# A change to a kernel

A Trainium2 kernel in Tile. Each change is traced through the code before it is run; then its result is given, and at the end why.

## The inputs

From the reference program:

~~~python
D_MODEL = 1024
BATCH = 1
SEQ = 256
DEPTH = 2
N_MIXERS = 4
D_FF = 2816
MEM_LEN = 256
X_HEADS = 4
X_HEAD_DIM = 128
X_WIDTH = X_HEADS * X_HEAD_DIM
POOL_WINDOWS = (2, 4, 8, 16)
POOL_GROUPS = len(POOL_WINDOWS)
POOL_GROUP_DIM = D_MODEL // POOL_GROUPS
DIFF_HEAD_DIM = 64
DIFF_HEADS = D_MODEL // (2 * DIFF_HEAD_DIM)
DIFF_QK = DIFF_HEADS * 2 * DIFF_HEAD_DIM
DIFF_V = DIFF_HEADS * 2 * DIFF_HEAD_DIM
Q_BLOCK = 128
MLSTM_HEADS = 4
MLSTM_HEAD_DIM = D_MODEL // MLSTM_HEADS
MLSTM_CONV = 4
MLSTM_CHUNK = 64
GLA_HEADS = 4
GLA_KEY_DIM = D_MODEL // 2 // GLA_HEADS
GLA_VALUE_DIM = D_MODEL // GLA_HEADS
GLA_GATE_RANK = 16
GLA_TAU = 16.0
GLA_CHUNK = 64
NORM_EPS = 1e-6
SUBLN_EPS = 1e-5
POOL_IN = D_MODEL + X_WIDTH
DIFF_IN = 2 * DIFF_QK + DIFF_V + X_WIDTH
MLSTM_IN = 4 * D_MODEL + 2 * MLSTM_HEADS + X_WIDTH
GLA_IN = 2 * GLA_HEADS * GLA_KEY_DIM + 2 * D_MODEL + GLA_GATE_RANK + X_WIDTH
MIX_OUT = D_MODEL + X_WIDTH
DEPTH_2 = 1
N_MEM = 256
NEG_INF = -1e30
def setup_inputs(seed=0):
    out = dict(first_inputs(seed))
    for name, value in second_inputs(seed + 1).items():
        if name != "x":
            out[name + "_2"] = value
    return out
def setup_inputs(seed=0):
    import zlib
    import numpy as np
    out = dict(_drawn_inputs(seed))
    spreads = {}
    factors = {'mem_norm_g': 5.274, 'diff_norm_g': 3.784}
    for name, (base, spread) in spreads.items():
        noise = np.random.default_rng([zlib.crc32(name.encode()), seed]).standard_normal(out[name].shape)
        drawn = base * np.exp(spread * noise) if base else spread * noise
        out[name] = __import__('jax').numpy.asarray(drawn.astype(out[name].dtype))
    for name, factor in factors.items():
        out[name] = (out[name] * factor).astype(out[name].dtype)
    return out
~~~

## The kernel

This version passes the check below. Parts that the changes do not touch are left out, as marked.

~~~python
import heapq
import math
from contextlib import ExitStack
import numpy as np
import concourse.bass as bass
import concourse.bacc as _bacc
import concourse.tile as _tile
from concourse import mybir
from concourse.bass_utils import run_bass_kernel_spmd as _run
F32 = mybir.dt.float32
FR = mybir.dt.float32r
AF = mybir.ActivationFunctionType
OP = mybir.AluOpType
AX = mybir.AxisListType
P = 128
D = 1024
S = 256
DFF = 2816
NF = DFF // P
EPS = 1e-6
SUB_EPS = 1e-5
LAM_INIT = 0.8 - 0.6 * math.exp(-0.3 * 1)
TOK = (slice(0, 128), slice(128, 256))
BOTH = slice(0, 256)
class Operand:
    def __init__(self, slots, per=2):
        self.slots, self.per = slots, per
        self.done = set()
    def get(self, k, h, cols):
        return self.slots[k // self.per][:, k % self.per, h, cols]
    def both(self, k):
        return self.slots[k // self.per][:, k % self.per].rearrange("p h n -> p (h n)")
    def mark(self, ks, ts=(0, 1)):
        self.done.update((k, t) for k in ks for t in ts)
    def has(self, ks, ts=(0, 1)):
        return all((k, t) in self.done for k in ks for t in ts)
class Entries:
    def __init__(self, op):
        self.op = op
    def __setitem__(self, k, slot):
        self.op.slots[k // 2] = slot
        self.op.mark((k, k + 1))
def stream_order():
    def ffn(i, tail, head=HEAD):
        seq, done = [], 0
        for f in range(NF):
            seq.append((f"up{i}", f))
            while f >= head and done < NF // 2 - tail and 2 * done + 3 <= f:
                seq.append((f"down{i}", done))
                done += 1
        return seq + [(f"down{i}", j) for j in range(done, NF // 2)]
    run = lambda name, *idx: [(name, i) for i in idx]
    out = ffn(0, TAIL)
    out += run("kv0", 0, 1, 2, 3) + run("pool_w_in", 4, 5, 0, 1, 2, 3) + run("pool_w_group", 0)
    out += run("pool_w_out", 4, 5, 0, 1, 2, 3)
    out += run("kv1", 0) + ffn(1, TAIL) + run("kv1", 1) + ffn(2, TAIL)
    out += run("kv1", 2, 3) + run("diff_w_in", 8, 9, 10, 11, 12, 13, 0, 4, 1, 5, 2, 6, 3, 7)
    out += run("diff_w_out", 4, 5, 0, 1, 2, 3)
    out += ffn(3, TAIL, 4)
    out += run("w_in", 6, 7, 0, 1, 2, 3, 8, 9, 4, 5, 10, 11) + run("w_out", 0, 1, 2, 3)
    out += run("w_ckv", 0, 1, 2, 3) + run("w_cq", 0, 1, 2, 3) + run("w_ckv", 4, 5, 6, 7) + run("w_co", 0, 1, 2, 3)
    out += ffn(4, TAIL, 4)
    return out
HEAD = 2
TAIL = 3
LEAD = 4
DIFF_DELAY = 8.0
SEG = ((0, slice(0, 128)), (1, slice(128, 384)))
class Net:
    def __init__(self, ctx, tc, A, out):
        self.tc, self.nc, self.A, self.out = tc, tc.nc, A, out
        pool = lambda name, bufs, **kw: ctx.enter_context(tc.tile_pool(name=name, bufs=bufs, **kw))
        self.const = pool("const", 1)
        self.raws = pool("raws", 3)
        self.wsp = pool("wsp", 2 * LEAD)
        self.act = pool("act", 18)
        self.rows = pool("rows", 4)
# ... lines 78 to 81 left out
        self.clock = 0.0
        self.pending, self.seq, self.polling = [], 0, False
        self.order = stream_order()
        self.ready, self.n_load, self.n_raw, self.n_used = [], 0, 0, 0
        self.raw_tiles = []
    def defer(self, dt, fn):
        self.seq += 1
        heapq.heappush(self.pending, (self.clock + dt, self.seq, fn))
    def tick(self, us):
        self.clock += us
        if self.polling:
            return
        self.polling = True
        while self.pending and self.pending[0][0] <= self.clock:
            heapq.heappop(self.pending)[2]()
        self.polling = False
    def until(self, cond):
        polling, self.polling = self.polling, True
        while not cond():
            heapq.heappop(self.pending)[2]()
        self.polling = polling
    def aslot(self, shape=(P, 2, 2, 256)):
        return self.act.tile(list(shape), FR, name="aslot", tag="act")
    def operand(self, n):
        return Operand([self.aslot() for _ in range(n // 2)])
    def row(self, shape=(P, D)):
        return self.rows.tile(list(shape), F32, name="row", tag="row")
    def hrow(self, shape):
        return self.hrows.tile(list(shape), F32, name="hrow", tag="hrow")
    def sm(self, n):
        return self.small.tile([P, n], F32, name="sm", tag="sm")
    def bank(self):
        return self.pmm.tile([P, 512], F32, name="mm", tag="mm")
    def abank(self):
        return self.pacc.tile([P, 512], F32, name="acc", tag="acc")
    def advance(self, want):
        while self.n_load < min(want, len(self.order)):
            while self.n_raw < min(self.n_load + 3, len(self.order)):
                name, idx = self.order[self.n_raw]
                raw = self.raws.tile([P, 2048], F32, name="raw")
                self.nc.sync.dma_start(raw, self.A[name][idx])
                self.raw_tiles.append(raw)
                self.n_raw += 1
            raw = self.raw_tiles.pop(0)
            halves = []
            for i in range(2):
                src = raw[:, i * 1024:(i + 1) * 1024]
                wh = self.wsp.tile([P, 1024], FR, name="wh")
                wl = self.wsp.tile([P, 1024], FR, name="wl")
                self.nc.scalar.activation(wh, src, AF.Copy)
                self.nc.vector.tensor_tensor(wl, src, wh.bitcast(F32), op=OP.subtract)
                halves.append((wh, wl))
            self.ready.append(halves)
            self.n_load += 1
    def load(self, name, idx):
        assert self.order[self.n_used] == (name, idx), (self.order[self.n_used], name, idx)
        self.n_used += 1
        self.advance(self.n_used)
        return self.ready.pop(0)
    def mms(self, jobs, opened=False):
        n = len(jobs)
        for i, (ps, l, r) in enumerate(jobs):
            self.nc.tensor.matmul(ps, l, r, start=(i == 0 and not opened), stop=(i == n - 1), skip_group_check=True)
            self.tick(max(0.107, ps.shape[-1] / 2400.0))
    @staticmethod
    def three(ps, lh, ll, rh, rl):
        return [(ps, lh, rh), (ps, lh, rl), (ps, ll, rh)]
    def ws(self, halves, x, combined=True):
        self.until(lambda: x.has(range(8)))
        out = []
        for m in range(2):
            ps = self.bank()
            jobs = []
            for k in range(8):
                wh, wl = halves[k // 4]
                c = slice((k % 4) * 256 + m * 128, (k % 4) * 256 + m * 128 + 128)
                jobs += [(ps, wh[:, c], x.both(k)), (ps[:, 256:512], wl[:, c], x.get(k, 0, BOTH))]
            self.mms(jobs)
            out.append(self.combine(ps) if combined else ps)
        return out
    def combine(self, ps, dst=None):
        t = self.hrow([P, 256]) if dst is None else dst
        self.nc.scalar.copy(t, ps[:, 256:512])
        self.nc.vector.tensor_tensor(t, ps[:, 0:256], t, op=OP.add)
        return t
    def rows_proj(self, name, i0, x, sink):
        hv = [self.load(name, i0), self.load(name, i0 + 1)]
        for t in range(2):
            self.until(lambda: x.has(range(8), (t,)))
            ps = self.bank()
            jobs = []
            for k in range(8):
                wh, wl = hv[k // 4][(k % 4) // 2]
                c = slice((k % 2) * 512, (k % 2) * 512 + 512)
                jobs += self.three(ps, x.get(k, 0, TOK[t]), x.get(k, 1, TOK[t]), wh[:, c], wl[:, c])
            self.mms(jobs)
            sink(ps, t)
    def down(self, accs, halves, x, j, t, last):
        ks = (2 * j, 2 * j + 1)
        self.until(lambda: x.has(ks, (t,)))
        jobs = []
        for i, k in enumerate(ks):
            wh, wl = halves[i]
            xh, xl = x.get(k, 0, TOK[t]), x.get(k, 1, TOK[t])
            jobs += [(n, l, w) for l, w in ((xh, wh), (xh, wl), (xl, wh)) for n in range(2)]
        if last:
            jobs.sort(key=lambda job: job[0])
        for i, (n, l, w) in enumerate(jobs):
            st = (t, n) not in accs
            if st:
                accs[t, n] = self.abank()
            self.nc.tensor.matmul(accs[t, n], l, w[:, n * 512:(n + 1) * 512], start=st,
                                  stop=last and i in (5, 11), skip_group_check=True)
            self.tick(0.213)
    def split(self, src, hi, lo, scale=None):
        nc = self.nc
        if scale is None:
            nc.scalar.activation(hi, src, AF.Copy)
            nc.vector.tensor_tensor(lo, src, hi.bitcast(F32), op=OP.subtract)
        else:
            nc.scalar.activation(hi, src, AF.Copy, scale=scale)
            nc.vector.scalar_tensor_tensor(lo, src, scale, hi.bitcast(F32), op0=OP.mult, op1=OP.subtract)
    def gain(self, src):
        g = self.row()
        self.nc.sync.dma_start(g, src.partition_broadcast(P))
        return g
    def rstd(self, ms, n):
        rs = self.sm(n)
        half = self.mhalf if n == 1 else self.mhalf.to_broadcast([P, n])
        self.nc.gpsimd.tensor_tensor(rs, ms, half, op=OP.pow)
        return rs
    def meansq(self, src, junk):
        nc = self.nc
        ss = self.sm(2)
        for i in range(2):
            nc.scalar.activation(junk[i], src[i], AF.Square, scale=1.0 / 32.0, accum_out=ss[:, i:i + 1])
        ms = self.sm(1)
        nc.vector.scalar_tensor_tensor(ms, ss[:, 0:1], EPS, ss[:, 1:2], op0=OP.add, op1=OP.add)
        return self.rstd(ms, 1)
    def transpose_rows(self, y, dst, t, n, k0=0, scale=None):
        nc = self.nc
        for b in range(0, n, 4):
            ps = self.bank()
            m = min(4, n - b)
            for j in range(m):
                nc.tensor.transpose(ps[:, j * 128:(j + 1) * 128], y[:, (b + j) * 128:(b + j + 1) * 128], self.ident)
            self.tick(0.107 * m)
            for j in range(0, m, 2):
                s = dst.slots[(k0 + b + j) // 2]
                src = ps[:, j * 128:(j + 2) * 128].rearrange("p (k n) -> p k n", k=2)
                sc = scale(b + j) if callable(scale) else scale
                self.split(src, s[:, :, 0, TOK[t]], s[:, :, 1, TOK[t]], sc)
        dst.mark(range(k0, k0 + n), (t,))
    def norm_T(self, x, g, dst, t, delay=5.0):
        nc = self.nc
        y = self.row()
        yh = (y[:, 0:512], y[:, 512:1024])
        xh = (x[:, 0:512], x[:, 512:1024])
        rs = self.meansq(xh, yh)
        for i in range(2):
            nc.vector.scalar_tensor_tensor(yh[i], xh[i], rs, g[:, i * 512:(i + 1) * 512], op0=OP.mult, op1=OP.mult)
        self.defer(delay, lambda: self.transpose_rows(y, dst, t, 8))
    def resid(self, t, factor, accs):
        for n in range(2):
            c = slice(n * 512, n * 512 + 512)
            self.nc.vector.scalar_tensor_tensor(self.X[t][:, c], accs[t, n], factor, self.X[t][:, c],
                                                op0=OP.mult, op1=OP.add)
# ... lines 249 to 262 left out
    def consts(self):
        nc, c = self.nc, self.const
        self.ident = c.tile([P, P], F32, name="ident")
        nc.gpsimd.memset(self.ident, 0.0)
        nc.gpsimd.affine_select(out=self.ident, in_=self.ident, compare_op=OP.not_equal, fill=1.0, base=0,
                                pattern=[[-1, P]], channel_multiplier=1)
        self.mhalf = c.tile([P, 1], F32, name="mhalf")
        nc.gpsimd.memset(self.mhalf, -0.5)
    def late_consts(self):
        nc, c = self.nc, self.const
        self.identr = c.tile([P, P], FR, name="identr")
        nc.scalar.activation(self.identr, self.ident, AF.Copy)
        for name in ("dist", "mask"):
            raw = self.hrow([P, 384])
            nc.sync.dma_start(raw, self.A["c_" + name])
            t = c.tile([P, 384], FR, name=name)
            nc.scalar.activation(t, raw, AF.Copy)
            setattr(self, name, t)
        self.rope = c.tile([P, 2, 160], F32, name="rope")
        nc.sync.dma_start(self.rope, self.A["c_rope"])
        self.cnt = c.tile([P, 64], F32, name="cnt")
        nc.sync.dma_start(self.cnt, self.A["c_cnt"])
        self.pscale = c.tile([P, 8], F32, name="pscale")
        nc.sync.dma_start(self.pscale, self.A["pool_scale"])
        dg = c.tile([P, 1], F32, name="dg")
        nc.sync.dma_start(dg, self.A["diff_norm_g"])
        self.dgain = c.tile([P, 1], F32, name="dgain")
        nc.vector.tensor_scalar(self.dgain, dg, 1.0 - LAM_INIT, None, op0=OP.mult)
        lp = self.hrow([P, 4, 64])
        nc.sync.dma_start(lp.rearrange("p a d -> p (a d)"), self.A["diff_lambda"].partition_broadcast(P))
        pr = self.hrow([P, 2, 64])
        for i in range(2):
            nc.vector.tensor_tensor(pr[:, i], lp[:, 2 * i], lp[:, 2 * i + 1], op=OP.mult)
        self.lsum = c.tile([P, 2], F32, name="lsum")
        nc.vector.tensor_reduce(self.lsum, pr, axis=AX.X, op=OP.add)
    def lam(self):
        nc = self.nc
        ex = self.sm(2)
        nc.scalar.activation(ex, self.lsum, AF.Exp)
        self.neglam = self.const.tile([P, 1], F32, name="neglam")
        nc.vector.tensor_tensor(self.neglam, ex[:, 1:2], ex[:, 0:1], op=OP.subtract)
        nc.vector.tensor_scalar(self.neglam, self.neglam, -LAM_INIT, None, op0=OP.add)
    def mem_norm(self, src, g_src):
        dst = self.operand(8)
        g = self.gain(g_src)
        for t in range(2):
            m = self.row()
            self.nc.sync.dma_start(m, src[TOK[t]])
            self.norm_T(m, g, dst, t)
        return dst
    def proj_T(self, name, i, x, dst, k0, scale=None):
        s = self.aslot()
        for m, y in enumerate(self.ws(self.load(name, i), x)):
            self.split(y, s[:, m, 0], s[:, m, 1], scale)
        assert len(dst.slots) == k0 // 2
        dst.slots.append(s)
        dst.mark((k0, k0 + 1))
    def values(self, name, i0, blocks, x, out):
        for n, b in enumerate(blocks):
            def sink(ps, t, b=b):
                s = self.aslot([P, 2, 512])
                self.split(ps, s[:, 0], s[:, 1])
                out[t, b] = s
            self.rows_proj(name, i0 + 2 * n, x, sink)
        return out
    def ffn(self, i, x, head=HEAD):
        nc = self.nc
        up, dn = f"up{i}", f"down{i}"
        hid = Operand([])
        accs = {}
        hv = [self.load(up, f) for f in range(head)]
        for f in range(0, head, 2):
            hid.slots.append(self.aslot())
        for t in range(2):
            self.until(lambda: x.has(range(8), (t,)))
            for f0 in range(0, head, 2):
                ps = self.bank()
                jobs = []
                for f in range(2):
                    for k in range(8):
                        wh, wl = hv[f0 + f][k // 4]
                        c = slice((k % 4) * 256, (k % 4) * 256 + 256)
                        jobs += self.three(ps[:, f * 256:(f + 1) * 256], x.get(k, 0, TOK[t]), x.get(k, 1, TOK[t]),
                                           wh[:, c], wl[:, c])
                self.mms(jobs)
                g, h = self.hrow([P, 2, P]), self.hrow([P, 2, P])
                p4 = ps.rearrange("p (f a n) -> p f a n", f=2, a=2)
                nc.scalar.activation(g, p4[:, :, 0], AF.Silu)
                nc.vector.tensor_tensor(h, g, p4[:, :, 1], op=OP.mult)
                self.defer(1.5, lambda h=h, t=t, f0=f0: self.transpose_rows(h.rearrange("p f n -> p (f n)"), hid, t,
                                                                            2, f0))
        nd, done = NF // 2, 0
        for f in range(head, NF):
            ps = self.ws(self.load(up, f), x)
            if f % 2 == 0:
                hid.slots.append(self.aslot())
            g, h = self.hrow([P, 256]), self.hrow([P, 256])
            nc.scalar.activation(g, ps[0], AF.Silu)
            nc.vector.tensor_tensor(h, g, ps[1], op=OP.mult)
            s = hid.slots[f // 2]
            self.split(h, s[:, f % 2, 0], s[:, f % 2, 1])
            hid.mark((f,))
            while done < nd - TAIL and 2 * done + 3 <= f:
                hd = self.load(dn, done)
                for t in range(2):
                    self.down(accs, hd, hid, done, t, False)
                done += 1
        tv = [(j, self.load(dn, j)) for j in range(done, nd)]
        def tail(t):
            for j, h in tv:
                self.down(accs, h, hid, j, t, j == nd - 1)
        return tail, accs
    def outproj(self, name, x, order, n_tail):
        accs = {}
        head, rest = order[:len(order) - n_tail], order[len(order) - n_tail:]
        for j in head:
            hd = self.load(name, j)
            for t in range(2):
                self.down(accs, hd, x, j, t, False)
        tv = [(j, self.load(name, j)) for j in rest]
        def tail(t):
            for j, h in tv:
                self.down(accs, h, x, j, t, j == rest[-1])
        return tail, accs
    def attn(self, q, k, nk, nd, value, served, dst, d0, delay=6.0):
        nc = self.nc
        H = 4
        pT = {}
        def rest(t, p):
            for b in range(0, H, 2):
                ps = self.bank()
# ... lines 394 to 445 left out
    def pool_group(self, ps, g):
# ... lines 447 to 453 left out
        for i in range(g + 1):
            d = 1 << i
            lo = 16 - (w - 2 * d)
            nxt = self.row([P, 2, 272])
            nc.vector.tensor_tensor(nxt[:, :, lo:272], cur[:, :, lo:272], cur[:, :, lo - d:272 - d], op=OP.add)
            cur = nxt
# ... lines 460 to 462 left out
        pl = self.hrow([P, 2, 256])
        nc.vector.scalar_tensor_tensor(pl, cur[:, :, 16:272], 1.0 / w, u[:, :, 16:272], op0=OP.mult, op1=OP.subtract)
        s = self.aslot()
        self.split(pl, s[:, :, 0], s[:, :, 1])
        return s
    def pool_mixer(self, h, kT, v):
        x = Operand({})
        xq = Operand([])
        for i in range(2):
            self.proj_T("pool_w_in", 4 + i, h, xq, 2 * i, 128 ** -0.5)
        xo = Entries(x)
        self.attn(xq, kT, 1, 1, lambda m, hh, j, l: v[m, 0][:, l, hh * 128:(hh + 1) * 128], lambda: True, xo, 8)
        pooled = []
        for g in range(4):
            pooled.append(self.pool_group(self.ws(self.load("pool_w_in", g), h, False), g))
        hv = self.load("pool_w_group", 0)
        def group(g):
            s = self.aslot()
            pg = Operand([pooled[g]])
            for m in range(2):
                ps = self.bank()
                jobs = []
                for c in range(2):
                    w0 = ((g % 2) * 2 + c) * 256 + m * 128
                    wh, wl = hv[g // 2]
                    jobs += [(ps, wh[:, w0:w0 + 128], pg.both(c)),
                             (ps[:, 256:512], wl[:, w0:w0 + 128], pg.get(c, 0, BOTH))]
                self.mms(jobs)
                self.split(self.combine(ps), s[:, m, 0], s[:, m, 1], self.pscale[:, 2 * g + m:2 * g + m + 1])
            xo[2 * g] = s
        group(0)
        group(1)
        group(2)
        self.defer(4.0, lambda: group(3))
        return self.outproj("pool_w_out", x, [4, 5, 0, 1, 2, 3], 3)
    def causal_softmax(self, ps):
        nc = self.nc
        e = self.hrow([P, 384])
        nm, su, r = self.sm(2), self.sm(2), self.sm(2)
        for t, sl in SEG:
            nc.vector.tensor_reduce(nm[:, t:t + 1], ps[:, sl], axis=AX.X, op=OP.max, negate=True)
            nc.scalar.activation(e[:, sl], ps[:, sl], AF.Exp, bias=nm[:, t:t + 1], accum_out=su[:, t:t + 1])
        nc.vector.reciprocal(r, su)
        return e, r
    def head_scores(self, ps, bias, q, k, idx, c):
        rs = slice(64 * c, 64 * c + 64)
        self.mms([(ps[:, 0:384], bias[0], bias[1])])
        for t, (o0, n) in ((0, (0, 128)), (1, (128, 256))):
            qh, ql = (q.slots[idx // 2][rs, idx % 2, l, TOK[t]] for l in range(2))
            kh, kl = (k.slots[idx // 2][rs, idx % 2, l, 0:n] for l in range(2))
            self.mms(self.three(ps[:, o0:o0 + n], qh, ql, kh, kl), opened=True)
    def causal_T(self, w):
        ps = self.bank()
        for b in range(3):
            self.nc.tensor.transpose(ps[:, b * 128:(b + 1) * 128], w[:, b * 128:(b + 1) * 128], self.ident)
        self.tick(0.321)
        s = self.aslot([P, 2, 384])
        self.split(ps[:, 0:384], s[:, 0], s[:, 1])
        return s
    def head_norm(self, ob, eps):
        nc = self.nc
        o4 = ob.rearrange("p (a d) -> p a d", a=4)
        sq = self.hrow([P, 4, 128])
        nc.scalar.activation(sq, o4, AF.Square, scale=128 ** -0.5)
        ss = self.sm(4)
        nc.vector.tensor_reduce(ss, sq, axis=AX.X, op=OP.add)
        nc.vector.tensor_scalar(ss, ss, eps, None, op0=OP.add)
        rs = self.rstd(ss, 4)
        on = self.hrow([P, 4, 128])
        nc.vector.tensor_tensor(on, o4, rs[:, :, None].to_broadcast([P, 4, 128]), op=OP.mult)
        return on
    def diff_scores(self, j, q, k, v, xo):
        nc = self.nc
        rows = []
        for hh in range(2):
            h = 2 * j + hh
            slope = self.hrows.tile([P, P], FR, name="slope", tag="slope", bufs=2)
# ... lines 540 to 551 left out
            rows.append(e0)
        def rest():
            wT = [self.causal_T(w) for w in rows]
            self.defer(1.5, lambda: pv(wT))
        def pv(wT):
# ... lines 557 to 569 left out
            self.defer(4.0, lambda: fin(on))
        def fin(on):
            s = self.aslot()
            ps = self.bank()
            for a in range(4):
                nc.tensor.transpose(ps[:, a * 128:(a + 1) * 128], on[:, a], self.ident)
            self.tick(0.428)
            for t in range(2):
                self.split(ps[:, t * 256:(t + 1) * 256].rearrange("p (h n) -> p h n", h=2), s[:, :, 0, TOK[t]],
                           s[:, :, 1, TOK[t]], self.dgain)
            xo[2 * j] = s
        self.defer(DIFF_DELAY, rest)
    def diff_mixer(self, h, kT, mv):
        v = self.values("diff_w_in", 8, (0, 1), h, {})
        x = Operand({})
        xo = Entries(x)
# ... lines 586 to 596 left out
    def rotate(self, x, cos, sin, dims):
        nc = self.nc
        half = dims // 2
        v = x.rearrange("p (h d) -> p h d", d=64)[:, :, 0:dims]
        xc, xs = self.hrow([P, 8, dims]), self.hrow([P, 8, dims])
        nc.vector.tensor_tensor(xc, v, cos[:, None, :].to_broadcast([P, 8, dims]), op=OP.mult)
        nc.vector.tensor_tensor(xs, v, sin[:, None, :].to_broadcast([P, 8, dims]), op=OP.mult)
        nc.vector.tensor_tensor(v[:, :, 0:half], xc[:, :, 0:half], xs[:, :, half:dims], op=OP.add)
        nc.vector.tensor_tensor(v[:, :, half:dims], xc[:, :, half:dims], xs[:, :, 0:half], op=OP.add)
    def rope_proj(self, i0, h, cos, sin, dims, scale, delay):
        dst = self.operand(4)
        def sink(ps, t):
            y = self.hrow([P, 512])
            self.nc.scalar.copy(y, ps)
            self.rotate(y, self.rope[:, t, cos], self.rope[:, t, sin], dims)
            self.defer(delay, lambda: self.transpose_rows(y, dst, t, 4, 0, scale))
        self.rows_proj("w_in", i0, h, sink)
        return dst
    def moba_scores(self, j, q, k, v, mo):
        nc = self.nc
        rows = []
        for c in range(2):
            ps = self.abank()
            self.head_scores(ps, (self.identr, self.mask), q, k, j, c)
            e, r = self.causal_softmax(ps)
            for t, sl in SEG:
                nc.vector.tensor_scalar(e[:, sl], e[:, sl], r[:, t:t + 1], None, op0=OP.mult)
            rows.append(e)
        def rest():
            for c in range(2):
                pT = self.causal_T(rows[c])
                self.defer(1.2, lambda c=c, pT=pT: pv(c, pT))
        def pv(c, pT):
            ob = self.bank()
            vc = slice(j * 128, (j + 1) * 128)
            for kt, src, o in ((0, slice(0, 256), ob[:, 0:256]), (1, slice(256, 384), ob[:, 128:256])):
                vt = v[kt, 0]
                self.mms(self.three(o, vt[:, 0, vc], vt[:, 1, vc], pT[:, 0, src], pT[:, 1, src]), opened=kt == 1)
            rs = slice(64 * c, 64 * c + 64)
            s = mo.slots[j // 2]
            self.split(ob[rs, 0:256], s[rs, j % 2, 0], s[rs, j % 2, 1])
            self.moba_parts += 1
            if c == 1:
                mo.mark((j,))
        return rest
    def block2_mixer(self, h):
        nc = self.nc
        sl = lambda a, n: slice(a, a + n)
        x = Operand({})
        xo = Entries(x)
        rqk = self.rope_proj(6, h, sl(32, 64), sl(96, 64), 64, lambda a: 0.125 if a else None, 3.0)
        q = self.rope_proj(0, h, sl(0, 16), sl(16, 16), 16, 0.125, 2.0)
        k = self.rope_proj(2, h, sl(0, 16), sl(16, 16), 16, None, 2.0)
        self.until(lambda: rqk.has(range(4)))
        dec = self.row([P, 4, 256])
        nc.sync.dma_start(dec.rearrange("p h n -> p (h n)"), self.A["c_decay"])
        AT = []
        for hd in range(4):
            rs = slice(64 * (hd % 2), 64 * (hd % 2) + 64)
            ps = self.abank()
            for kt, c0, o in ((0, 0, ps[:, 0:256]), (1, 128, ps[:, 256:384])):
                qh, ql = (rqk.slots[0][rs, hd // 2, l, c0:256] for l in range(2))
                kh, kl = (rqk.slots[1][rs, hd // 2, l, TOK[kt]] for l in range(2))
                self.mms(self.three(o, kh, kl, qh, ql), opened=kt == 1)
            a = self.hrow([P, 384])
            nc.vector.tensor_tensor(a[:, 0:256], ps[:, 0:256], dec[:, hd], op=OP.mult)
            nc.vector.tensor_tensor(a[:, 256:384], ps[:, 256:384], dec[:, hd, 0:128], op=OP.mult)
            s = self.aslot([P, 2, 384])
            self.split(a, s[:, 0], s[:, 1])
            AT.append(s)
        mo, ro = Operand([self.aslot() for _ in range(2)]), self.operand(4)
        rv, mv, on = {}, {}, {}
        self.values("w_in", 8, (0,), h, rv)
        def ret_out(t):
            ob = self.bank()
            for hd in range(4):
                vc = slice(hd * 128, (hd + 1) * 128)
                jobs = []
                for kt in range(t + 1):
                    a = (128 * t) if kt == 0 else 256
                    jobs += self.three(ob[:, vc], AT[hd][:, 0, a:a + 128], AT[hd][:, 1, a:a + 128],
                                       rv[kt, 0][:, 0, vc], rv[kt, 0][:, 1, vc])
                self.mms(jobs, opened=hd > 0)
            on[t] = self.head_norm(ob, EPS)
        self.until(lambda: q.has(range(4)) and k.has(range(4)))
        self.moba_parts = 0
        rest = [self.moba_scores(j, q, k, mv, mo) for j in range(2)]
        self.defer(1.5, lambda: ret_out(0))
        self.defer(3.0, lambda: ret_out(1))
        self.defer(5.0, lambda: rest.append(self.moba_scores(2, q, k, mv, mo)))
        self.defer(7.0, lambda: rest.append(self.moba_scores(3, q, k, mv, mo)))
        self.values("w_in", 4, (0,), h, mv)
        self.until(lambda: len(rest) == 4)
        for j in range(4):
            self.defer(1.0 + 3.0 * j, rest[j])
        def sink_g(ps, t):
            gate = self.hrow([P, 512])
            nc.scalar.activation(gate, ps, AF.Silu)
            yf = on[t].rearrange("p h d -> p (h d)")
            nc.vector.tensor_tensor(yf, yf, gate, op=OP.mult)
            self.defer(3.0, lambda: self.transpose_rows(yf, ro, t, 4))
        self.rows_proj("w_in", 10, h, sink_g)
        y = Operand(mo.slots + ro.slots)
        y.has = lambda ks, ts=(0, 1): all((mo if kk < 4 else ro).has((kk % 4,), ts) for kk in ks)
        return self.outproj("w_out", y, [0, 1, 2, 3], 4)
    def cross(self, h, kT, mT):
        q = Operand([])
        for i in range(4):
            self.proj_T("w_cq", i, h, q, 2 * i, 256 ** -0.5)
        v = {}
        x = Operand({})
        value = lambda m, hh, j, l: v[m, hh // 2][:, l, (hh % 2) * 256 + j * 128:(hh % 2) * 256 + j * 128 + 128]
        self.attn(q, kT, 2, 2, value, lambda: len(v) == 4, Entries(x), 0, delay=12.0)
        self.values("w_ckv", 4, (0, 1), mT, v)
        return self.outproj("w_co", x, [0, 1, 2, 3], 4)
    def program(self):
        nc, A = self.nc, self.A
        self.X = [self.const.tile([P, D], F32, name=f"X{t}") for t in range(2)]
        for t in range(2):
            nc.sync.dma_start(self.X[t], A["x"][TOK[t]])
        self.consts()
        def boundary(tail, accs, post, g_src, delay=6.0):
            g = self.gain(g_src)
            dst = self.operand(8)
            for t in range(2):
                tail(t)
                post(t, accs)
                self.norm_T(self.X[t], g, dst, t, delay)
            return dst
        half = lambda t, a: self.resid(t, 0.5, a)
        full = lambda t, a: self.resid(t, 1.0, a)
        g = self.gain(A["norm_g"][0])
        x = self.operand(8)
        for t in range(2):
            self.norm_T(self.X[t], g, x, t)
        tail, accs = self.ffn(0, x)
        self.late_consts()
        mT = self.mem_norm(A["mem"], A["mem_norm_g"])
        x = boundary(tail, accs, half, A["norm_g"][1])
        self.until(lambda: mT.has(range(8)))
        kT = Operand([])
        for i in range(2):
            self.proj_T("kv0", i, mT, kT, 2 * i)
        v = self.values("kv0", 2, (0,), mT, {})
        tail, accs = self.pool_mixer(x, kT, v)
        x = boundary(tail, accs, full, A["norm_g"][2])
        kT = Operand([])
        self.proj_T("kv1", 0, mT, kT, 0)
        tail, accs = self.ffn(1, x)
        x = boundary(tail, accs, half, A["norm_g"][3])
        self.proj_T("kv1", 1, mT, kT, 2)
        tail, accs = self.ffn(2, x)
        x = boundary(tail, accs, half, A["norm_g"][4])
        v = self.values("kv1", 2, (0,), mT, {})
        tail, accs = self.diff_mixer(x, kT, v)
        x = boundary(tail, accs, full, A["norm_g"][5])
        tail, accs = self.ffn(3, x, 4)
        def fin(t, accs):
            self.resid(t, 0.5, accs)
            y = self.row()
            xt = self.X[t]
            rs = self.meansq((xt[:, 0:512], xt[:, 512:1024]), (y[:, 0:512], y[:, 512:1024]))
            nc.vector.scalar_tensor_tensor(xt, xt, rs, gf, op0=OP.mult, op1=OP.mult)
        gf = self.gain(A["final_norm_g"])
        x = boundary(tail, accs, fin, A["g_pre_mix"], 10.0)
        tail, accs = self.block2_mixer(x)
        mT = self.mem_norm(A["mem_2"], A["g_mem"])
        gp = self.gain(A["g_post_mix"])
        x = boundary(tail, accs, lambda t, a: self.resid_norm(t, gp, a), A["g_pre_cross"], 10.0)
        self.until(lambda: mT.has(range(8)))
        kT = Operand([])
        for i in range(4):
            self.proj_T("w_ckv", i, mT, kT, 2 * i)
# ... lines 770 to 774 left out
        for t in range(2):
            tail(t)
            self.resid_norm(t, gp3, accs)
            nc.sync.dma_start(self.out[TOK[t]], self.X[t])
def _stationary(w, cols=None):
    n = w.shape[1] // 256
    return np.ascontiguousarray(w.reshape(8, P, n, 256).transpose(2, 1, 0, 3)).reshape(n, P, 2048)
def _gate_up(w):
    return np.ascontiguousarray(w.reshape(8, P, 2, NF, P).transpose(3, 1, 0, 2, 4)).reshape(NF, P, 2048)
def _down(w):
    n = w.shape[0] // 256
    return np.ascontiguousarray(w.reshape(n, 2, P, D).transpose(0, 2, 1, 3)).reshape(n, P, 2048)
def _rows(w):
    n = w.shape[1] // 512
    return np.ascontiguousarray(w.reshape(2, 4, P, n, 512).transpose(3, 0, 2, 1, 4)).reshape(2 * n, P, 2048)
def _cat(*a):
    return np.concatenate(a, axis=0)
def _tables():
# ... lines 793 to 815 left out
    dec = np.where(df >= 0, np.exp(lg[None, :, None] * np.maximum(df, 0)), 0.0).astype(f).reshape(P, 1024)
    c = np.ascontiguousarray
    return {"c_dist": c(dist), "c_mask": c(mask), "c_rope": c(rope), "c_cnt": c(cnt), "c_decay": c(dec)}
def kernel(**inputs):
    a = {k: np.asarray(v) for k, v in inputs.items()}
    c = np.ascontiguousarray
    ins = {"x": c(a["x"][0]), "mem": c(a["mem"][0]), "mem_2": c(a["mem_2"][0]),
           "norm_g": c(a["norm_g"].reshape(6, D)), "mem_norm_g": a["mem_norm_g"], "final_norm_g": a["final_norm_g"],
           "pool_scale": c(a["pool_scale"].reshape(8, P).T), "diff_norm_g": c(a["diff_norm_g"].reshape(P, 1)),
           "diff_lambda": c(a["diff_lambda"].reshape(256))}
# ... lines 826 to 840 left out
    ins["diff_w_out"] = _down(a["diff_w_out"][0])
    ins["w_in"] = _rows(a["w_in_2"][0])
    ins["w_out"] = _down(a["w_out_2"][0])
    ins["w_cq"] = _stationary(a["w_cq_2"][0])
    ckv = a["w_ckv_2"][0]
    ins["w_ckv"] = _cat(_stationary(ckv[:, :1024]), _rows(ckv[:, 1024:]))
    ins["w_co"] = _down(a["w_co_2"][0])
    ins.update(_tables())
    nc = _bacc.Bacc("TRN2", target_bir_lowering=False, num_devices=1)
    A = {k: nc.dram_tensor(k, v.shape, mybir.dt.from_np(v.dtype), kind="ExternalInput").ap() for k, v in ins.items()}
    out = nc.dram_tensor("out", [S, D], F32, kind="ExternalOutput").ap()
    with _tile.TileContext(nc) as tc:
        with ExitStack() as ctx:
            Net(ctx, tc, A, out).program()
    res = _run(nc, [ins], core_ids=[0])
    return res.results[0]["out"].reshape(1, S, D)
~~~

## The check

Each version is built for the chip and then run in the instruction-level simulator with its race detector on. The run must end, and the outputs must be finite and agree with the reference within bounds. A version can fail by a data race, a semaphore race, a deadlock, NaN or inf, wrong values, a read of memory that it has not written, or a refusal by the build. The simulator fills memory that was never written with NaN and refuses most reads of bytes that still belong to an earlier tile. Tile gives a tile its slot at its first write; tiles of one tag take their slots in the order in which the code first writes them, while other ready work may be reordered; a deadlock over slots is found when the kernel is built.

## Change 1, to the kernel above

~~~diff
--- before.py
+++ after.py
@@ -57,13 +57,17 @@
     out += run("kv1", 2, 3) + run("diff_w_in", 8, 9, 10, 11, 12, 13, 0, 4, 1, 5, 2, 6, 3, 7)
     out += run("diff_w_out", 4, 5, 0, 1, 2, 3)
     out += ffn(3, TAIL, 4)
-    out += run("w_in", 6, 7, 0, 1, 2, 3, 8, 9, 4, 5, 10, 11) + run("w_out", 0, 1, 2, 3)
+    out += run("w_in", 6, 7, 0, 1, 2, 3, 4, 5, 8, 9, 10, 11) + run("w_out", 0, 1, 2, 3)
     out += run("w_ckv", 0, 1, 2, 3) + run("w_cq", 0, 1, 2, 3) + run("w_ckv", 4, 5, 6, 7) + run("w_co", 0, 1, 2, 3)
     out += ffn(4, TAIL, 4)
     return out
 HEAD = 2
 TAIL = 3
 LEAD = 4
+HALF_GAP = 1.0
+REFILL = 1.5
+REFILL_GAP = 2.4
+MANUAL = True
 DIFF_DELAY = 8.0
 SEG = ((0, slice(0, 128)), (1, slice(128, 384)))
 class Net:
@@ -96,9 +100,11 @@
             heapq.heappop(self.pending)[2]()
         self.polling = False
     def until(self, cond):
+        while not cond():
+            self.step()
+    def step(self):
         polling, self.polling = self.polling, True
-        while not cond():
-            heapq.heappop(self.pending)[2]()
+        heapq.heappop(self.pending)[2]()
         self.polling = polling
     def aslot(self, shape=(P, 2, 2, 256)):
         return self.act.tile(list(shape), FR, name="aslot", tag="act")
@@ -114,30 +120,45 @@
         return self.pmm.tile([P, 512], F32, name="mm", tag="mm")
     def abank(self):
         return self.pacc.tile([P, 512], F32, name="acc", tag="acc")
-    def advance(self, want):
-        while self.n_load < min(want, len(self.order)):
-            while self.n_raw < min(self.n_load + 3, len(self.order)):
-                name, idx = self.order[self.n_raw]
-                raw = self.raws.tile([P, 2048], F32, name="raw")
-                self.nc.sync.dma_start(raw, self.A[name][idx])
-                self.raw_tiles.append(raw)
-                self.n_raw += 1
-            raw = self.raw_tiles.pop(0)
-            halves = []
-            for i in range(2):
-                src = raw[:, i * 1024:(i + 1) * 1024]
-                wh = self.wsp.tile([P, 1024], FR, name="wh")
-                wl = self.wsp.tile([P, 1024], FR, name="wl")
-                self.nc.scalar.activation(wh, src, AF.Copy)
-                self.nc.vector.tensor_tensor(wl, src, wh.bitcast(F32), op=OP.subtract)
-                halves.append((wh, wl))
-            self.ready.append(halves)
-            self.n_load += 1
+    def fetch(self):
+        if self.n_raw < len(self.order):
+            name, idx = self.order[self.n_raw]
+            raw = self.raws.tile([P, 2048], F32, name="raw")
+            self.nc.sync.dma_start(raw, self.A[name][idx])
+            self.raw_tiles.append(raw)
+            self.n_raw += 1
+    def convert(self, now=False):
+        if self.n_load == len(self.order):
+            return
+        raw = self.raw_tiles.pop(0)
+        halves = []
+        self.n_load += 1
+        self.ready.append(halves)
+        def half(i):
+            src = raw[:, i * 1024:(i + 1) * 1024]
+            wh = self.wsp.tile([P, 1024], FR, name="wh")
+            wl = self.wsp.tile([P, 1024], FR, name="wl")
+            self.nc.scalar.activation(wh, src, AF.Copy)
+            self.nc.vector.tensor_tensor(wl, src, wh.bitcast(F32), op=OP.subtract)
+            halves.append((wh, wl))
+            if i:
+                self.fetch()
+        half(0)
+        if now:
+            half(1)
+        else:
+            self.defer(HALF_GAP, lambda: half(1))
     def load(self, name, idx):
         assert self.order[self.n_used] == (name, idx), (self.order[self.n_used], name, idx)
         self.n_used += 1
-        self.advance(self.n_used)
-        return self.ready.pop(0)
+        while not self.ready:
+            self.step()
+        h = self.ready.pop(0)
+        self.until(lambda: len(h) == 2)
+        return h
+    def release(self, n=1):
+        for i in range(n):
+            self.defer(REFILL + i * REFILL_GAP, self.convert)
     def mms(self, jobs, opened=False):
         n = len(jobs)
         for i, (ps, l, r) in enumerate(jobs):
@@ -158,6 +179,7 @@
                 jobs += [(ps, wh[:, c], x.both(k)), (ps[:, 256:512], wl[:, c], x.get(k, 0, BOTH))]
             self.mms(jobs)
             out.append(self.combine(ps) if combined else ps)
+        self.release()
         return out
     def combine(self, ps, dst=None):
         t = self.hrow([P, 256]) if dst is None else dst
@@ -175,6 +197,8 @@
                 c = slice((k % 2) * 512, (k % 2) * 512 + 512)
                 jobs += self.three(ps, x.get(k, 0, TOK[t]), x.get(k, 1, TOK[t]), wh[:, c], wl[:, c])
             self.mms(jobs)
+            if t:
+                self.release(2)
             sink(ps, t)
     def down(self, accs, halves, x, j, t, last):
         ks = (2 * j, 2 * j + 1)
@@ -193,6 +217,8 @@
             self.nc.tensor.matmul(accs[t, n], l, w[:, n * 512:(n + 1) * 512], start=st,
                                   stop=last and i in (5, 11), skip_group_check=True)
             self.tick(0.213)
+        if t:
+            self.release()
     def split(self, src, hi, lo, scale=None):
         nc = self.nc
         if scale is None:
@@ -345,6 +371,8 @@
                         jobs += self.three(ps[:, f * 256:(f + 1) * 256], x.get(k, 0, TOK[t]), x.get(k, 1, TOK[t]),
                                            wh[:, c], wl[:, c])
                 self.mms(jobs)
+                if t:
+                    self.release(2)
                 g, h = self.hrow([P, 2, P]), self.hrow([P, 2, P])
                 p4 = ps.rearrange("p (f a n) -> p f a n", f=2, a=2)
                 nc.scalar.activation(g, p4[:, :, 0], AF.Silu)
@@ -490,6 +518,8 @@
                 self.mms(jobs)
                 self.split(self.combine(ps), s[:, m, 0], s[:, m, 1], self.pscale[:, 2 * g + m:2 * g + m + 1])
             xo[2 * g] = s
+            if g == 3:
+                self.release()
         group(0)
         group(1)
         group(2)
@@ -635,23 +665,15 @@
             rs = slice(64 * c, 64 * c + 64)
             s = mo.slots[j // 2]
             self.split(ob[rs, 0:256], s[rs, j % 2, 0], s[rs, j % 2, 1])
-            self.moba_parts += 1
             if c == 1:
                 mo.mark((j,))
         return rest
     def block2_mixer(self, h):
         nc = self.nc
         sl = lambda a, n: slice(a, a + n)
-        x = Operand({})
-        xo = Entries(x)
-        rqk = self.rope_proj(6, h, sl(32, 64), sl(96, 64), 64, lambda a: 0.125 if a else None, 3.0)
-        q = self.rope_proj(0, h, sl(0, 16), sl(16, 16), 16, 0.125, 2.0)
-        k = self.rope_proj(2, h, sl(0, 16), sl(16, 16), 16, None, 2.0)
-        self.until(lambda: rqk.has(range(4)))
-        dec = self.row([P, 4, 256])
-        nc.sync.dma_start(dec.rearrange("p h n -> p (h n)"), self.A["c_decay"])
-        AT = []
-        for hd in range(4):
+        mo, ro = Operand([]), Operand([])
+        rv, mv, on, AT = {}, {}, {}, []
+        def ret_scores(hd):
             rs = slice(64 * (hd % 2), 64 * (hd % 2) + 64)
             ps = self.abank()
             for kt, c0, o in ((0, 0, ps[:, 0:256]), (1, 128, ps[:, 256:384])):
@@ -664,9 +686,6 @@
             s = self.aslot([P, 2, 384])
             self.split(a, s[:, 0], s[:, 1])
             AT.append(s)
-        mo, ro = Operand([self.aslot() for _ in range(2)]), self.operand(4)
-        rv, mv, on = {}, {}, {}
-        self.values("w_in", 8, (0,), h, rv)
         def ret_out(t):
             ob = self.bank()
             for hd in range(4):
@@ -678,23 +697,41 @@
                                        rv[kt, 0][:, 0, vc], rv[kt, 0][:, 1, vc])
                 self.mms(jobs, opened=hd > 0)
             on[t] = self.head_norm(ob, EPS)
-        self.until(lambda: q.has(range(4)) and k.has(range(4)))
-        self.moba_parts = 0
-        rest = [self.moba_scores(j, q, k, mv, mo) for j in range(2)]
-        self.defer(1.5, lambda: ret_out(0))
-        self.defer(3.0, lambda: ret_out(1))
-        self.defer(5.0, lambda: rest.append(self.moba_scores(2, q, k, mv, mo)))
-        self.defer(7.0, lambda: rest.append(self.moba_scores(3, q, k, mv, mo)))
-        self.values("w_in", 4, (0,), h, mv)
-        self.until(lambda: len(rest) == 4)
-        for j in range(4):
-            self.defer(1.0 + 3.0 * j, rest[j])
         def sink_g(ps, t):
             gate = self.hrow([P, 512])
             nc.scalar.activation(gate, ps, AF.Silu)
+            self.until(lambda: t in on)
             yf = on[t].rearrange("p h d -> p (h d)")
             nc.vector.tensor_tensor(yf, yf, gate, op=OP.mult)
             self.defer(3.0, lambda: self.transpose_rows(yf, ro, t, 4))
+        dec = self.row([P, 4, 256])
+        nc.sync.dma_start(dec.rearrange("p h n -> p (h n)"), self.A["c_decay"])
+        rqk = self.rope_proj(6, h, sl(32, 64), sl(96, 64), 64, lambda a: 0.125 if a else None, 5.0)
+        q = self.rope_proj(0, h, sl(0, 16), sl(16, 16), 16, 0.125, 4.0)
+        self.until(lambda: rqk.has(range(4)))
+        for hd in range(4):
+            self.defer(2.0 + 2.0 * hd, lambda hd=hd: ret_scores(hd))
+        k = self.rope_proj(2, h, sl(0, 16), sl(16, 16), 16, None, 4.0)
+        rest = []
+        scores = lambda j: rest.append(self.moba_scores(j, q, k, mv, mo))
+        def moba_in():
+            mo.slots += [self.aslot() for _ in range(2)]
+            ro.slots += [self.aslot() for _ in range(2)]
+        self.defer(0.5, lambda: self.until(lambda: q.has(range(4)) and k.has(range(4))))
+        self.defer(5.5, lambda: scores(0))
+        self.defer(9.5, lambda: scores(1))
+        self.values("w_in", 4, (0,), h, mv)
+        self.until(lambda: len(rest) == 2)
+        moba_in()
+        self.defer(4.0, lambda: rest[0]())
+        self.defer(6.0, lambda: scores(2))
+        self.defer(8.0, lambda: rest[1]())
+        self.values("w_in", 8, (0,), h, rv)
+        self.defer(0.5, lambda: scores(3))
+        self.defer(2.0, lambda: ret_out(0))
+        self.defer(4.0, lambda: rest[2]())
+        self.defer(5.0, lambda: ret_out(1))
+        self.defer(11.0, lambda: rest[3]())
         self.rows_proj("w_in", 10, h, sink_g)
         y = Operand(mo.slots + ro.slots)
         y.has = lambda ks, ts=(0, 1): all((mo if kk < 4 else ro).has((kk % 4,), ts) for kk in ks)
@@ -712,8 +749,12 @@
     def program(self):
         nc, A = self.nc, self.A
         self.X = [self.const.tile([P, D], F32, name=f"X{t}") for t in range(2)]
-        for t in range(2):
-            nc.sync.dma_start(self.X[t], A["x"][TOK[t]])
+        nc.sync.dma_start(self.X[0], A["x"][TOK[0]])
+        g = self.gain(A["norm_g"][0])
+        self.fetch()
+        nc.sync.dma_start(self.X[1], A["x"][TOK[1]])
+        self.fetch()
+        self.fetch()
         self.consts()
         def boundary(tail, accs, post, g_src, delay=6.0):
             g = self.gain(g_src)
@@ -725,10 +766,12 @@
             return dst
         half = lambda t, a: self.resid(t, 0.5, a)
         full = lambda t, a: self.resid(t, 1.0, a)
-        g = self.gain(A["norm_g"][0])
         x = self.operand(8)
-        for t in range(2):
-            self.norm_T(self.X[t], g, x, t)
+        self.norm_T(self.X[0], g, x, 0)
+        self.convert(True)
+        self.norm_T(self.X[1], g, x, 1)
+        for i in range(1, LEAD):
+            self.convert(True)
         tail, accs = self.ffn(0, x)
         self.late_consts()
         mT = self.mem_norm(A["mem"], A["mem_norm_g"])
@@ -851,6 +894,8 @@
     out = nc.dram_tensor("out", [S, D], F32, kind="ExternalOutput").ap()
     with _tile.TileContext(nc) as tc:
         with ExitStack() as ctx:
+            if MANUAL:
+                ctx.enter_context(tc.manual_schedule())
             Net(ctx, tc, A, out).program()
     res = _run(nc, [ins], core_ids=[0])
     return res.results[0]["out"].reshape(1, S, D)
~~~

### Trace

1. The hunks in order.
 - stream_order: w_in 4,5 now come before 8,9. Four constants are added.
 - until/step: the heap pop is factored out.
 - advance becomes fetch, convert, load and release. These touch raws (3 bufs) and wsp tags wh and wl (8 bufs each).
 - ws, rows_proj, down, the ffn head and group(3) gain release calls.
 - moba_parts goes. block2_mixer is reordered (act, row, hrow, abank, bank).
 - program: startup DMAs are reordered and four convert(True) calls are added.
 - kernel: tc.manual_schedule() is entered.

2. Are releases balanced against loads? Start: three fetch() calls, then convert(True) four times. Each runs half(0), half(1) and one fetch, so 8 wh and 8 wl tiles are live, which is 2 * LEAD. One ws call takes one load and releases once. rows_proj takes two and does release(2) at t=1. down releases at t=1, in tails too, since tail(1) goes over each j once. The ffn head releases 2 per f0 at t=1: head=2 gives 2, head=4 gives 4. pool_w_group is released in group(3), which runs once. Every printed load therefore has exactly one release, issued after its last matmul. The calls in the unseen part of diff_mixer are not visible.

3. Can load find an empty heap? `while not self.ready: self.step()` needs a convert pending. Loads held without release peak at 4: ffn(3, x, 4) and ffn(4) heads, and the w_out and w_co tails with n_tail 4. LEAD is 4, so the fourth is in ready or pending. In the pool mixer the group weight plus w_out 1,2,3 also makes 4. There group(3) is deferred 4.0, and down(4) alone ticks 24 * 0.213 = 5.1, so it has run earlier. At the end of the stream convert returns early and ready already holds the rest. No empty pop follows.

4. Can raw_tiles.pop(0) meet an empty list? Raws leave at half 0 and are refilled at half 1. Failure needs four converts begun with no half 1 between. Releases arrive about 2.5 us or more apart, or in pairs spaced 2.4, while half 1 comes 1.0 after. until pops by heap time, so half 1 sorts before the next convert. A long deferred function could stack two converts at one tick; four would need the entire window consumed within it. This closes. The fetch follows the raw's last reader, so the raw slot wait points backward in code.

5. Does a half-loaded weight get used? load ends with `self.until(lambda: len(h) == 2)`. Ready gets the list before half(0) but load waits for both. The convert order equals self.order because raw_tiles and ready are both FIFO. Closed.

6. With manual_schedule the emitted order is taken as the code order, so a slot whose release is written later than its next taker could deadlock. wsp: each new pair is written after a release call, hence after the old readers. Startup rows: g, y0, y1 are three of 4. mem_norm: g, m0, y0, m1 are four; y1 follows the last read of m0, so a slot is free. boundary with fin: gf, g, y0 and the junk row are four; at t=1 the junk row and gf have had their last access before y1 is written. dec then joins y0 and y1 as the third. Rows close.

7. Act slots in block2, 18 available. h 4, rqk 2, q 2, k 2 make 10. ret_scores run at 2, 4, 6, 8 after rqk, while k's projection ticks 10.2, so AT reaches 4 (14) and rqk then ends (12). mv makes 14. scores(0) and scores(1) read only slot j // 2 = 0 of q and k, so q[0] and k[0] end (12) before `len(rest) == 2`. rest[0] adds two causal_T tiles and mo[0]: 15, falling to 13. rest[1] overlaps at most both rv tiles: 13 + 2 + 2 = 17. Later scores(3) releases q[1] and k[1], ret_out releases AT and rv, and rest[2] adds mo[1] and two pT. ro is written after sink_g. The peak stays under 18.

8. Are the new deferred readers after their writers?
 - ret_scores reads rqk after `self.until(lambda: rqk.has(range(4)))`, and dec's DMA is earlier; Tile orders the DMA.
 - scores(0) at 5.5 follows the deferred until on q and k at 0.5; the last k transpose is due at 4.0 and sorts before it.
 - pv reads mv[0,0] and mv[1,0]; rest[0] is deferred only after values("w_in", 4) has returned.
 - moba_in fills mo.slots before any rest is queued.
 - ret_out reads rv after values("w_in", 8) returned, and AT in append order 0 to 3.
 - sink_g has `self.until(lambda: t in on)`.
 - y joins mo.slots + ro.slots, both populated by then. y.has gates every down.

9. Do w_in loads match the stream? rope_proj 6, 0, 2; values 4; values 8; rows_proj 10, each taking i0 and i0+1: 6,7,0,1,2,3,4,5,8,9,10,11. The assert holds.

10. PSUM. ret_scores and moba_scores use abank as before; in ret_scores the second kt matmul goes with opened=True onto columns whose bits the first start cleared; the Trainium skill states such a write overwrites where the bit is clear and accumulates where set, so its columns 256:384 are right. Between start and finish of one mms, polled functions use other tiles; two live tiles never share a bank. Scores need abanks while no accs are live: the ffn tail is finished at entry, and scores(3) runs during rows_proj 10, before outproj. Bank counts are in left-out lines of __init__.

11. hrow pressure. Previously eight moba e tiles could be live before rest; now scores(2) follows rest[0] and scores(3) follows rest[1] (deferred 8.0, while values ticks 10.2), so about four. rope y tiles live 5.0 or 4.0 instead of 3.0 or 2.0, against a 5.1 gap between sinks. The hrows count is not printed, but block2's printed peak drops.

12. Startup. norm_T uses ident and mhalf from consts(), called before it. gain for norm_g[0] moved up; x = operand(8) precedes norm_T. For their slots the SP queue's raw DMAs wait only on conversions written earlier, so none of these waits points forward. moba_parts has no printed reader left; x and xo in block2 have none either.

13. Weighing. No fault was found on printed lines. The riskiest access is the refill of wh/wl in code order, closed by the release after the last matmul and by the deferral. What remains is slot capacity under fixed order in the left-out parts of attn and diff_mixer, whose failure would be a build-time deadlock. The forecast is a pass.

Verdict before the run: it passes the check (chance of passing: 80 in 100).

### Result

The version passed the check.

## Why change 1 passed

A near version deadlocked:

~~~text
DeadlockException: Deadlock detected!
Tile raw_131 (needed by I-132, InstDMACopy from kernel.py::127) is waiting for a slot of tag 'raw' (without tag= or offset=, a tile's tag is its name) of pool 'raws' (bufs=3); all of that tag's slots are held by raw_111, raw_113, raw_115.
If the tiles on a line above must be live at the same time, raise bufs= for their tag or give some of them another tag.
  line 879, in kernel: with _tile.TileContext(nc) as tc:
~~~

From that version to this one (the hunks that bear on the fault; 5 others are left out):

~~~diff
--- before.py
+++ after.py
@@ -121,6 +121,6 @@
     def abank(self):
         return self.pacc.tile([P, 512], F32, name="acc", tag="acc")
-    def convert(self):
-        while self.n_raw < min(self.n_load + 3, len(self.order)):
+    def fetch(self):
+        if self.n_raw < len(self.order):
             name, idx = self.order[self.n_raw]
             raw = self.raws.tile([P, 2048], F32, name="raw")
@@ -128,4 +128,5 @@
             self.raw_tiles.append(raw)
             self.n_raw += 1
+    def convert(self, now=False):
         if self.n_load == len(self.order):
             return
@@ -141,6 +142,11 @@
             self.nc.vector.tensor_tensor(wl, src, wh.bitcast(F32), op=OP.subtract)
             halves.append((wh, wl))
+            if i:
+                self.fetch()
         half(0)
-        self.defer(HALF_GAP, lambda: half(1))
+        if now:
+            half(1)
+        else:
+            self.defer(HALF_GAP, lambda: half(1))
     def load(self, name, idx):
         assert self.order[self.n_used] == (name, idx), (self.order[self.n_used], name, idx)
@@ -739,5 +752,8 @@
         nc.sync.dma_start(self.X[0], A["x"][TOK[0]])
         g = self.gain(A["norm_g"][0])
+        self.fetch()
         nc.sync.dma_start(self.X[1], A["x"][TOK[1]])
+        self.fetch()
+        self.fetch()
         self.consts()
         def boundary(tail, accs, post, g_src, delay=6.0):
@@ -753,8 +769,8 @@
         x = self.operand(8)
         self.norm_T(self.X[0], g, x, 0)
-        self.convert()
+        self.convert(True)
         self.norm_T(self.X[1], g, x, 1)
         for i in range(1, LEAD):
-            self.convert()
+            self.convert(True)
         tail, accs = self.ffn(0, x)
         self.late_consts()
~~~

The easiest place to break is the three-slot `raws` pool. A fourth `self.nc.sync.dma_start(raw, ...)` needs a slot whose last reader does not stand behind work that needs this load. Here `if i: self.fetch()` puts each refill after half 1, the raw's last reader. At startup three `fetch()` calls fill the slots, and `convert(True)` emits both halves at once.

The near version refilled at the head of `convert`, by `while self.n_raw < min(self.n_load + 3, len(self.order))`, and always deferred `half(1)`. Its first startup `convert()` fetched three raws and emitted only half 0 of the first. `norm_T` defers without ticking, so no half 1 ran. The second call had `n_load` 1 and `n_raw` 3, and asked for a fourth raw. The message fits: `raw_131` waits while `raw_111`, `raw_113` and `raw_115` hold all three slots. The message names only the tiles; by the printed code the first raw still lacks its last readers, the `activation` and the `tensor_tensor` of half 1, whose `half(1)` is on the heap.

Moving the fetch alone would not do: the fourth startup `convert()` would pop an empty `raw_tiles` (not run), so `now=True` matters too.

The old `advance` emitted both halves before its next fetch. The deciding rule comes from the message: a tile cannot take a slot while all slots of its tag are held. That the fixed order of `manual_schedule` is needed for it is not run.

On a chip. No chip run of this version is shown, and a pass in the simulator leaves that open.

The trace in hindsight. The forecast was right. Step 4 decided it: "The fetch follows the raw's last reader"; step 12 repeats this for startup. Step 4's "about 2.5 us or more apart" is weak: if the 4.0 timer fires `group(3)` after 19 of the 24 matmuls of the first two `down` calls (12 each, so inside the one with t=1), its release precedes theirs by 5 * 0.213, about 1.1; the pass shows that no convert found `raw_tiles` empty all the same. Step 13 ranks the wh/wl refill riskiest, but the near version broke on `raw`. Step 6 assumed what `manual_schedule` does. Steps 2, 10, 11 and 13 left doubts on unprinted lines of `diff_mixer`, `attn` and `__init__`; the pass settles slot capacity for this build.

To carry over. When conversions of a prefetched tile are split and part is deferred, check that each refill of its pool is written after the deferred last reader, and run the startup calls by hand, where no tick has yet emitted the deferred half.
